# A change to a kernel

A Trainium2 kernel in raw Bass. Each change is traced through the code before it is run; then its result is given, and at the end why.

## The inputs

From the reference program:

~~~python
D_MODEL = 1024
BATCH = 1
SEQ = 1024
DEPTH = 1
MIX_WIDTH = D_MODEL
GDN_WIDTH = MIX_WIDTH // 2
GDN_HEAD_DIM = 64
GDN_HEADS = GDN_WIDTH // GDN_HEAD_DIM
GDN_CHUNK = 64
CONV_K = 5
SGU_WIDTH = MIX_WIDTH - GDN_WIDTH
SGU_GROUPS = 4
SGU_GROUP_DIM = SGU_WIDTH // SGU_GROUPS
SGU_CHUNK = 128
FF_DIM = 4 * D_MODEL
EPS = 1e-6
SPLIT_SIZES = (GDN_WIDTH, GDN_WIDTH, GDN_WIDTH, GDN_WIDTH,
               GDN_HEADS, GDN_HEADS, GDN_HEADS, GDN_HEADS,
               SGU_WIDTH, SGU_WIDTH)
SPLIT_POINTS = tuple(int(s) for s in np.cumsum(SPLIT_SIZES)[:-1])
IN_COLS = sum(SPLIT_SIZES)
_first_inputs = first_inputs
_narrow_inputs = first_inputs
CHUNK = 64
SSM_WIDTH = D_MODEL // 2
SSM_GROUP = 16
SSM_GROUPS = SSM_WIDTH // SSM_GROUP
SSM_STATE = 64
CONV_WIDTH = D_MODEL // 2
CONV_K_2 = 3
FFN_HIDDEN = ((8 * D_MODEL // 3 + 255) // 256) * 256
IN_COLS_2 = SSM_WIDTH + 3 * CONV_WIDTH + 2 * D_MODEL
ALPHA = (2.0 * DEPTH) ** 0.25
BETA = (8.0 * DEPTH) ** -0.25
def setup_inputs(seed=0):
    out = dict(first_inputs(seed))
    for name, value in second_inputs(seed + 1).items():
        if name != "x":
            out[name + "_2"] = value
    return out
def setup_inputs(seed=0):
    import zlib
    import numpy as np
    out = dict(_drawn_inputs(seed))
    spreads = {}
    factors = {'glu_b_2': 2.921}
    for name, (base, spread) in spreads.items():
        noise = np.random.default_rng([zlib.crc32(name.encode()), seed]).standard_normal(out[name].shape)
        drawn = base * np.exp(spread * noise) if base else spread * noise
        out[name] = __import__('jax').numpy.asarray(drawn.astype(out[name].dtype))
    for name, factor in factors.items():
        out[name] = (out[name] * factor).astype(out[name].dtype)
    return out
~~~

## The kernel

This version passes the check below. Parts that the changes do not touch are left out, as marked.

~~~python
from contextlib import ExitStack
import numpy as np
# ... lines 3 to 8 stand in the diff
P = 128
SEQ = 1024
D = 1024
NT = SEQ // P
KT = D // P
BANKS = 8
# ... lines 15 to 18 left out
FF = 4096
# ... lines 20 to 31 left out
F2_ROUNDS = F2 // 256
# ... lines 33 to 38 left out
LEVELS = 7
MASKS = 2 * LEVELS + 4
# ... lines 41 to 61 left out
G_MIXT = G_GDN + NT * GDN_ROUND
G_WOUT = G_MIXT + 8
G_NORM2 = G_WOUT + 16
G_FF = G_NORM2 + 16
FF_ROUND = 24
FF_ROUNDS = FF // 512
# ... lines 68 to 77 left out
G_WO = G_MRG + MRG_ROUNDS * MRG_ROUND
G_LN1 = G_WO + 16
G_F2 = G_LN1 + 16
F2_ROUND = 24
def build(nc, A, out, consts):
    with ExitStack() as ctx:
# ... lines 84 to 89 stand in the diff
            size = int(np.prod(shape))
            assert at + size <= WORDS
            v = sb[0:parts, at:at + size]
            if len(shape) == 2:
                v = v.rearrange("p (a b) -> p a b", b=shape[1])
# ... lines 95 to 100 stand in the diff
        ring = [area(AT_W, 8, 512), area(AT_W + 4096, 8, 512)]
        ring_wide = [area(AT_W, 4, 1024), area(AT_W + 4096, 4, 1024)]
        masks = area(AT_CONST, MASKS, P)
        ident, ones = masks[:, 2 * LEVELS + 2, :], masks[:, 2 * LEVELS + 3, :]
        at = AT_CONST + MASKS * P
# ... lines 106 to 108 left out
        ssum = area(at, NT)
        rstd = area(at + 8, NT)
        mean = area(at + 16, NT)
# ... lines 112 to 158 left out
        S = [area(gd + 2560 + 512 * d, HEADS, HD, parts=HD) for d in range(2)]
# ... lines 160 to 164 left out
        QTr = area(gd + 1024, HEADS, P, parts=HD)
        QdT = area(gd + 2048, HEADS, P, parts=HD)
# ... lines 167 to 174 stand in the diff
        YA = area(AT_WORK + 4096, WT, SEQ)
        M = area(AT_WORK + 8192, KT, SEQ)
        gT = area(AT_WORK + 8192, WT, SEQ)
        T2 = AT_WORK + 16384
        zp = [area(T2 + 1280 * b, 10 * P) for b in range(2)]
# ... lines 180 to 187 stand in the diff
        taps2 = area(at2 + 32, WT, 3)
        bias_now = area(at2 + 44, 2, 2)
# ... lines 190 to 247 left out
        full = [sem(f"full{b}") for b in range(BANKS)]
        drained = [sem(f"drained{b}") for b in range(BANKS)]
        consts_in = sem("consts_in")
        x_in = sem("x_in")
        slab_in = [sem(f"slab_in{b}") for b in range(2)]
# ... lines 253 to 257 left out
        norm_sums = sem("norm_sums")
# ... lines 259 to 282 left out
        gdn_over = sem("gdn_over")
# ... lines 284 to 289 stand in the diff
            g = start + k
            use = g // BANKS
            return g % BANKS, (use if i is None else i * (per // BANKS) + use)
        def wait_full(eng, start, k, i=None, per=0):
            b, use = where(start, k, i, per)
            eng.wait_ge(full[b], use + 1)
            return b
        def wait_drained(eng, start, k, i=None, per=0):
            b, use = where(start, k, i, per)
            eng.wait_ge(drained[b], use + 1)
        def wait_bank(eng, start, k, i=None, per=0):
            b, use = where(start, k, i, per)
# ... lines 302 to 307 stand in the diff
        last_f2 = G_F2 + (F2_ROUNDS - 1) * F2_ROUND
        w_in, w_out, w_ff1, w_ff2 = A["w_in"], A["w_out"], A["w_ff1"], A["w_ff2"]
# ... lines 310 to 319 left out
        def _(sp):
            xv = A["x"].rearrange("(p j) d -> p j d", j=NT)
            for h in range(2):
                sp.dma_start(X[:, 4 * h:4 * h + 4, :], xv[:, 4 * h:4 * h + 4, :]).then_inc(x_in, 16)
            sp.dma_start(gain, A["norm_mix"].partition_broadcast(P)).then_inc(gain_in, 16)
# ... lines 325 to 331 left out
            sp.dma_start(dt_row[:, 8:16], A["dt_bias_bwd"].partition_broadcast(P)).then_inc(consts_in, 16)
            sp.dma_start(alog_row[:, 0:8], A["a_log_fwd"].partition_broadcast(P)).then_inc(consts_in, 16)
            sp.dma_start(alog_row[:, 8:16], A["a_log_bwd"].partition_broadcast(P)).then_inc(consts_in, 16)
            sp.dma_start(wgate, w_in[:, 4 * GW:4 * GW + 32].rearrange("(k p) n -> p k n", p=P)).then_inc(wgate_in, 16)
            for n, c0 in enumerate(slab_cols):
                if n >= 2:
                    wait_full(sp, *slab_last[n - 2])
                sp.dma_start(ring[n % 2], w_in[:, c0:c0 + 512].rearrange("(k p) n -> p k n", p=P)
                             ).then_inc(slab_in[n % 2], 16)
                if n == 4:
                    wait_drained(sp, G_QKV, 47)
                    sp.dma_start(sgu_w, A["sgu_wT"].rearrange("g s t -> s g t")).then_inc(sguw_in, 16)
# ... lines 344 to 346 left out
            for h in range(2):
                sp.dma_start(ring[h], w_out[:, 512 * h:512 * h + 512].rearrange("(k p) n -> p k n", p=P)
# ... lines 349 to 361 stand in the diff
            wi2 = A["w_in_2"].rearrange("(k p) n -> p k n", p=P)
            wait_full(sp, last_ff, 7)
            sp.dma_start(ring[0], wi2[:, :, 0:512]).then_inc(slab_in[0], 16)
# ... lines 365 to 372 stand in the diff
            for dst, name in ((b_re, "b_re"), (b_im, "b_im"), (c_re, "c_re"), (c_im, "c_im")):
                sp.dma_start(dst, A[name]).then_inc(ssm_in, 16)
            sp.dma_start(iota, A["counts"].partition_broadcast(SSM_P)).then_inc(ssm_in, 16)
            sp.dma_start(d_row, A["ssm_d"].partition_broadcast(P)).then_inc(ssm_in, 16)
            sp.dma_start(u_row, A["b_in"].rearrange("(a n) -> a n", a=1)[0, 0:W2].partition_broadcast(P)).then_inc(ssm_in, 16)
            sp.wait_ge(norm_rows, 24)
            sp.dma_start(gain, A["ln1_g"].partition_broadcast(P)).then_inc(gain_in, 16)
            sp.dma_start(shift, A["ln1_b"].partition_broadcast(P)).then_inc(gain_in, 16)
# ... lines 381 to 386 left out
            sp.dma_start(ring[0], wi2[:, :, 1024:1536]).then_inc(slab_in[0], 16)
            wait_full(sp, G_HCB, 7)
            sp.dma_start(ring[1], wi2[:, :, 1536:2048]).then_inc(slab_in[1], 16)
            wait_full(sp, G_HCB, 15)
            sp.dma_start(ring[0][:, 0:4, :], A["glu_w"].rearrange("(k p) n -> p k n", p=P)).then_inc(slab_in[0], 16)
            wsv = A["w_ssm_out"].rearrange("(k p) (n c) -> p k n c", p=P, c=4)
            wcv = A["w_conv_out"].rearrange("(k p) (n c) -> p k n c", p=P, c=4)
            with sp.Fori(0, MRG_ROUNDS) as i:
                wait_full(sp, G_MRG - MRG_ROUND, 13, i, MRG_ROUND)
                sp.dma_start(ring[1][:, :, 0:256], wi2[:, :, bass.ds(i * 256 + 2048, 256)]).then_inc(slab_in[1], 16)
                sp.dma_start(ring[1][:, :, 256:512], wi2[:, :, bass.ds(i * 256 + 3072, 256)]).then_inc(slab_in[1], 16)
                wait_full(sp, G_MRG - MRG_ROUND, 15, i, MRG_ROUND)
                sp.dma_start(ring[0][:, 0:4, 0:256].rearrange("p k (n c) -> p k n c", c=4), wsv[:, :, bass.ds(i * 64, 64), :]).then_inc(slab_in[0], 16)
                sp.dma_start(ring[0][:, 0:4, 256:512].rearrange("p k (n c) -> p k n c", c=4), wcv[:, :, bass.ds(i * 64, 64), :]).then_inc(slab_in[0], 16)
# ... lines 401 to 403 left out
            sp.dma_start(ring[1], wov[:, :, 0:512]).then_inc(slab_in[1], 16)
            wait_full(sp, last_mrg, 15)
# ... lines 406 to 418 stand in the diff
            ov = out.rearrange("(p j) d -> p j d", j=NT)
            for j in range(NT):
                sp.wait_ge(ln_rows, 8 + j + 1)
                sp.dma_start(ov[:, j, :], X[:, j, :]).then_inc(out_done, 16)
            sp.wait_ge(out_done, 16 * NT)
        @block.tensor
        def _(pe):
# ... lines 426 to 497 left out
            with pe.Fori(0, NT) as i:
                for d in range(2):
# ... lines 500 to 517 left out
                    for n in range(2):
                        for h in range(2):
                            b = bank(3 + 2 * n + h)
                            for q in range(4):
                                at = 8 * n + 4 * h + q
# ... lines 523 to 602 left out
            for t in range(NT):
# ... lines 604 to 607 left out
                mm.then_inc(full[b], 1)
            for t in range(NT):
                wait_drained(pe, G_MIXT, t)
            for n in range(2):
                pe.wait_ge(slab_in[n], 16 * 4)
                row_tiles(n, G_WOUT, 8 * n, src=mixT)
# ... lines 614 to 639 stand in the diff
            def product(start, k0, out_ap, terms, i=None, per=0):
                b = wait_bank(pe, start, k0, i, per)
                for n, (lhs, rhs) in enumerate(terms):
                    mm = nc.tensor.matmul(out_ap(b), lhs, rhs, start=(n == 0), stop=(n == len(terms) - 1))
                mm.then_inc(full[b], 1)
            pe.wait_ge(slab_in[0], 16 * 13)
            row_tiles(0, G_U, 0)
            pe.wait_ge(ssm_pre, 1)
            with pe.Fori(0, SSM_ROUNDS) as i:
                def bank(k):
                    return wait_bank(pe, G_SSM, k, i, SSM_ROUND)
                pe.wait_ge(ssm_w, i + 1)
                for n, src in enumerate((wt_re, wt_im)):
# ... lines 653 to 656 left out
                    mm.then_inc(full[b], 1)
# ... lines 658 to 663 left out
                mm.then_inc(full[b], 1)
# ... lines 665 to 669 left out
                for n, wl in enumerate((wl_re, wl_im)):
# ... lines 671 to 676 left out
                    mm.then_inc(full[b], 1)
                pe.wait_ge(toep_in, i * 16 * SUB + 16 * SUB + 16)
                pe.wait_ge(ssm_state, i + 1)
                for n in range(2):
                    b = bank(6 + n)
                    for q in range(2):
# ... lines 683 to 685 left out
                        nc.tensor.matmul(o, d_re[:, g, :], v_re[:, g, SSM_C:SSM_C + P], start=False, stop=False)
                        mm = nc.tensor.matmul(o, d_im[:, g, :], v_im[:, g, SSM_C:SSM_C + P], start=False, stop=True)
                    mm.then_inc(full[b], 1)
            for n, slot in enumerate((1, 0, 1)):
                pe.wait_ge(slab_in[slot], 16 * (13 + (n + 1) // 2))
                for ft in range(4):
                    feature_tile(slot, ft, G_HCB, 8 * n + 2 * ft)
            for j in range(NT):
                b = wait_bank(pe, G_YT, j)
                for q in range(4):
                    mm = turn(ps[:, b, q * P:(q + 1) * P], U[:, j, q * P:(q + 1) * P])
                mm.then_inc(full[b], 1)
            pe.wait_ge(slab_in[0], 16 * 15)
            for j in range(NT):
                wait_drained(pe, G_YT, j)
            for ft in range(4):
                feature_tile(0, ft, G_GLU, 2 * ft, kts=4, src=gT)
            for k in range(8):
                wait_drained(pe, G_GLU, k)
            with pe.Fori(0, MRG_ROUNDS) as i:
                pe.wait_ge(slab_in[1], i * 32 + 16 * 16)
                pe.wait_ge(slab_in[0], i * 32 + 16 * 17)
                for ft in range(2):
                    for h in range(2):
                        hc = slice(512 * h, 512 * h + 512)
                        k0 = 4 * (2 * ft + h)
                        ca = slice(ft * P, ft * P + P)
                        cb = slice(256 + ft * P, 256 + ft * P + P)
                        for n, (slot, cols, src, kts) in enumerate(((1, ca, H, 8), (1, cb, H, 8),
                                                                    (0, ca, YA, 4), (0, cb, BZ, 4))):
                            product(G_MRG, k0 + n, lambda b: ps[:, b, :],
                                    [(ring[slot][:, k, cols], src[:, k, hc]) for k in range(kts)], i, MRG_ROUND)
            for k in range(3, 16, 4):
                wait_drained(pe, last_mrg, k)
            pe.wait_ge(merged_rows, 8 + 4 * MRG_ROUNDS)
            for n, slot in enumerate((1, 0)):
                pe.wait_ge(slab_in[slot], 16 * (23 if slot == 1 else 24))
                row_tiles(slot, G_WO, 8 * n, src=M)
            def ln_rows_to_features(start):
                for j in range(NT):
                    pe.wait_ge(ln_rows, j + 1)
                    for h in range(2):
                        b = wait_bank(pe, start, 2 * j + h)
                        for q in range(4):
                            k = 4 * h + q
                            mm = turn(ps[:, b, q * P:(q + 1) * P], X[:, j, k * P:(k + 1) * P])
                        mm.then_inc(full[b], 1)
# ... lines 733 to 755 stand in the diff
            def then(ins):
                ins.then_inc(act_step, 1)
                steps[0] += 1
                act.wait_ge(act_step, steps[0])
            def square_sums(src, waits):
                for j in range(NT):
                    waits(j)
                    nc.scalar.activation(xn[:, j, :], src[:, j, :], ACT.Square,
                                         accum_out=ssum[:, j:j + 1]).then_inc(norm_sums, 1)
            asked = [0]
            def root(n):
                asked[0] += 1
                act.wait_ge(root_ask, asked[0])
                nc.scalar.activation(rs_root[:, 0:n], rs_arg[:, 0:n], ACT.Sqrt).then_inc(root_done, 1)
            def copy_features(start, dst_of):
                for j in range(NT):
                    for h in range(2):
                        b = wait_full(act, start, 2 * j + h)
                        nc.scalar.copy(dst_of(j, h), ps[:, b, :].rearrange("p (k c) -> p k c", c=P)
                                       ).then_inc(drained[b], 1)
            def natural(j, h):
                return H[:, 4 * h:4 * h + 4, :].rearrange("p k (c j) -> p k c j", j=8)[:, :, :, j]
            def strided(j, h):
                return H[:, 4 * h:4 * h + 4, j * P:(j + 1) * P]
            square_sums(X, lambda j: act.wait_ge(x_in, 32))
# ... lines 781 to 857 left out
            for t in range(NT):
                b = wait_full(act, G_MIXT, t)
                nc.scalar.copy(mixT[:, 0:4, :].rearrange("p k (j c) -> p k j c", j=8)[:, :, :, 16 * t:16 * t + 16],
                               ps[:, b, :].rearrange("p (k c j) -> p k j c", c=16, j=8)).then_inc(drained[b], 1)
            def after_wout(j):
# ... lines 863 to 881 stand in the diff
            act.wait_ge(ssm_angle, 1)
            nc.scalar.activation(s_sin, s_th, ACT.Sin)
            nc.scalar.activation(s_half, s_th, ACT.Sin, scale=0.5).then_inc(ssm_sin, 1)
            with act.Fori(0, SSM_ROUNDS) as i:
                def drain(k, dst, parts, width):
# ... lines 887 to 898 left out
            for k in range(8):
                b = wait_full(act, G_HCB, k)
                nc.scalar.activation(BZ[:, k // 2, 512 * (k % 2):512 * (k % 2) + 512], ps[:, b, :], ACT.Identity,
                                     bias=bias_col[:, k // 2:k // 2 + 1]).then_inc(drained[b], 1)
# ... lines 903 to 912 left out
            with act.Fori(0, MRG_ROUNDS) as i:
                wait_drained(act, G_MRG - MRG_ROUND, 13, i, MRG_ROUND)
                nc.scalar.copy(bias_now[:, 0, :], bias_col[:, bass.ds(i * 2 + 12, 2)])
                nc.scalar.copy(bias_now[:, 1, :], bias_col[:, bass.ds(i * 2 + 20, 2)]).then_inc(bias_set, 1)
                act.wait_ge(bias_set, i + 1)
                for ft in range(2):
                    for h in range(2):
# ... lines 920 to 922 left out
                        for n in range(2):
                            b = wait_full(act, G_MRG, k0 + n, i, MRG_ROUND)
                            nc.scalar.activation(sig[2 * (r % 2) + n], ps[:, b, :], ACT.Sigmoid,
                                                 bias=bias_now[:, n, ft:ft + 1]
                                                 ).then_inc(drained[b], 1)
            def layer_sums(waits, count):
                for j in range(NT):
                    waits(j)
                    nc.scalar.activation(xn[:, j, :], X[:, j, :], ACT.Copy, accum_out=ssum[:, j:j + 1]
                                         ).then_inc(ln_sum, 1)
                act.wait_ge(ln_mean, count)
                act.wait_ge(ln_sum, count * NT)
                for j in range(NT):
                    nc.scalar.activation(xn[:, j, :], X[:, j, :], ACT.Square, bias=mean[:, j:j + 1],
                                         accum_out=rstd[:, j:j + 1]).then_inc(ln_sq, 1)
                root(NT)
                act.wait_ge(ln_sq, count * NT)
                act.wait_ge(ln_mean2, count)
                for j in range(NT):
                    nc.scalar.activation(xn[:, j, :], X[:, j, :], ACT.Identity, bias=ssum[:, j:j + 1],
                                         scale=rs_y[:, j:j + 1]).then_inc(ln_scaled, 1)
            def after_wo(j):
                if j == 0:
# ... lines 946 to 958 stand in the diff
            layer_sums(after_f2, 2)
        @block.vector
        def _(dve):
# ... lines 962 to 1185 left out
            for h in range(2):
                for t in range(NT):
                    b = wait_full(dve, G_WOUT, 8 * h + t)
                    V.tensor_tensor(X[:, t, 512 * h:512 * h + 512], xin[:, t, 512 * h:512 * h + 512], ps[:, b, :],
                                    ALU.add).then_inc(drained[b], 1)
            for t in range(NT):
# ... lines 1192 to 1203 stand in the diff
            dve.wait_ge(ssm_in, 16 * 10)
            mul, add, sub = ALU.mult, ALU.add, ALU.subtract
# ... lines 1206 to 1247 left out
            def power_rows(first, count, by):
                lo, hi = slice(1, 1 + count), slice(first, first + count)
# ... lines 1250 to 1446 left out
            def layer_rows(count):
                dve.wait_ge(ln_sum, count * NT)
                V.tensor_scalar(mean, ssum, -1.0 / D, None, mul).then_inc(ln_mean, 1)
                dve.wait_ge(ln_sq, count * NT)
                V.tensor_scalar(rs_arg[:, 0:NT], rstd, 1.0 / D, LN_EPS, mul, add).then_inc(root_ask, 1)
                inverse_root(NT)
                V.tensor_tensor(ssum, mean, rs_y[:, 0:NT], mul).then_inc(ln_mean2, 1)
                dve.wait_ge(gain_in, 16 * (3 + 2 * count))
                for j in range(NT):
                    dve.wait_ge(ln_scaled, (count - 1) * NT + j + 1)
                    then(V.tensor_tensor(X[:, j, :], xn[:, j, :], gain, mul))
                    V.tensor_tensor(X[:, j, :], X[:, j, :], shift, add).then_inc(ln_rows, 1)
            layer_rows(1)
            dve.wait_ge(ln_rows, 8)
            for j in range(NT):
# ... lines 1462 to 1478 stand in the diff
GDN_OWN = 12
SSM_OWN = 35
PI_IN = 3.1415925
def kernel(**inputs):
# ... lines 1483 to 1513 left out
    A = {n: nc.dram_tensor(f"in_{n}", a.shape, _mybir.dt.from_np(a.dtype), kind="ExternalInput").ap()
# ... lines 1515 to 1519 left out
~~~

## The check

Each version is built for the chip and then run in the instruction-level simulator with its race detector on. The run must end, and the outputs must be finite and agree with the reference within bounds. A version can fail by a data race, a semaphore race, a deadlock, NaN or inf, wrong values, a read of memory that it has not written, or a refusal by the build. The simulator fills memory that was never written with NaN and refuses most reads of bytes that still belong to an earlier tile.

## Change 1, to the kernel above

~~~diff
--- before.py
+++ after.py
@@ -3,6 +3,7 @@
 import concourse.bass as bass
 from concourse import mybir
 F32 = mybir.dt.float32
+F32R = mybir.dt.float32r
 ALU = mybir.AluOpType
 ACT = mybir.ActivationFunctionType
 AX_X = mybir.AxisListType.X
@@ -84,6 +85,7 @@
         def sem(name):
             return ctx.enter_context(nc.semaphore(name))
         WORDS = 52736
+        arena = (nc.sbuf_base + 31) // 32 * 32
         sb = ctx.enter_context(nc.sbuf_tensor("sb", [P, WORDS], F32))
         ps = ctx.enter_context(nc.psum_tensor("ps", [P, BANKS, 512], F32))
         def area(at, *shape, parts=P):
@@ -95,6 +97,12 @@
             elif len(shape) == 3:
                 v = v.rearrange("p (a b c) -> p a b c", b=shape[1], c=shape[2])
             return v
+        def split_area(name, at, *shape):
+            assert at + int(np.prod(shape)) <= WORDS
+            return nc.alloc_sbuf_tensor_at(name, [P, *shape], F32R, offset=arena + 4 * at)
+        def plain_area(name, at, *shape):
+            assert at + int(np.prod(shape)) <= WORDS
+            return nc.alloc_sbuf_tensor_at(name, [P, *shape], F32, offset=arena + 4 * at).ap()
         AT_X, AT_H, AT_W, AT_WORK, AT_CONST = 0, 8192, 16384, 24576, 46336
         X = area(AT_X, NT, D)
         H = area(AT_H, KT, SEQ)
@@ -167,8 +175,12 @@
         wT = area(gd + 3072, HEADS, P, parts=HD)
         mixT = H
         xin = area(AT_WORK, NT, D)
-        ffT = area(AT_WORK, 4, SEQ)
-        fft = [area(AT_WORK + 4096 + 512 * b, 512) for b in range(2)]
+        Hs = [split_area(f"H_{n}", AT_H + 8192 * q, KT, SEQ) for q, n in enumerate(("hi", "lo"))]
+        ffs = [split_area(f"ff_{n}", AT_WORK + 4096 * q, 4, SEQ) for q, n in enumerate(("hi", "lo"))]
+        ws = [[split_area(f"w{b}_{n}", AT_WORK + 8192 + 4096 * b + 2048 * q, 2048) for q, n in enumerate(("hi", "lo"))]
+              for b in range(2)]
+        wraw = [plain_area(f"wraw{b}", AT_WORK + 16384 + 2048 * b, 2048) for b in range(2)]
+        fft = [plain_area(f"fft{b}", AT_WORK + 20480 + 512 * b, 512) for b in range(2)]
         xn = area(AT_WORK + 8192, NT, D)
         BZ = area(AT_WORK, WT, SEQ)
         U = area(AT_WORK + 4096, NT, W2)
@@ -180,8 +192,12 @@
         d_row = area(T2 + 2560, W2)
         u_row = area(T2 + 3072, W2)
         sig = [area(T2 + 512 * b, 512) for b in range(4)]
-        hid = area(AT_WORK, 2, SEQ)
-        hg = [area(AT_WORK + 4096 + 512 * b, 512) for b in range(2)]
+        hids = [split_area(f"hid_{n}", AT_WORK + 2048 * q, 2, SEQ) for q, n in enumerate(("hi", "lo"))]
+        ws2 = [[split_area(f"v{b}_{n}", AT_WORK + 4096 + 4096 * b + 2048 * q, 2048) for q, n in enumerate(("hi", "lo"))]
+               for b in range(3)]
+        wraw2 = [plain_area(f"vraw{b}", AT_WORK + 16384 + 2048 * b, 2048) for b in range(3)]
+        hg = [plain_area(f"hg{b}", AT_WORK + 16384 + 6144 + 512 * b, 512) for b in range(2)]
+        assert AT_WORK + 16384 + 6144 + 1024 <= AT_CONST + 2 * LEVELS * P
         at2 = AT_CONST
         bias_col = area(at2, 28)
         glu_col = area(at2 + 28, WT)
@@ -284,6 +300,17 @@
         mix_rows = sem("mix_rows")
         xin_in = sem("xin_in")
         relu_done = sem("relu_done")
+        square_done = sem("square_done")
+        raw_in = [sem(f"raw_in{b}") for b in range(2)]
+        raw2_in = [sem(f"raw2_in{b}") for b in range(3)]
+        w_hi = sem("w_hi")
+        w_lo = sem("w_lo")
+        v_hi = sem("v_hi")
+        v_lo = sem("v_lo")
+        feat_hi = sem("feat_hi")
+        ff_hi = sem("ff_hi")
+        hid_f = sem("hid_f")
+        hid_hi = sem("hid_hi")
         out_done = sem("out_done")
         block = ctx.enter_context(nc.Block())
         def where(start, k, i=None, per=0):
@@ -302,6 +329,21 @@
             if i is not None or use > 0:
                 eng.wait_ge(drained[b], use)
             return b
+        HI_LO = ((0, 0), (0, 1), (1, 0))
+        FF_SLAB_END = (3, 7, 15, 23)
+        def ff_slab_done(eng, q, i):
+            start = G_FF if q >= 0 else G_FF - FF_ROUND
+            if isinstance(i, int):
+                if q >= 0 or i > 0:
+                    wait_full(eng, start + i * FF_ROUND, FF_SLAB_END[q])
+            else:
+                wait_full(eng, start, FF_SLAB_END[q], i, FF_ROUND)
+        def at_round(start, i, per):
+            return (start + i * per, {}) if isinstance(i, int) else (start, dict(i=i, per=per))
+        def rounds(eng, count, body):
+            with eng.Fori(0, count - 1) as i:
+                body(i, False)
+            body(count - 1, True)
         def strided_view(hview):
             return hview.rearrange("p k (c j) -> p k c j", j=8)
         last_mrg = G_MRG + (MRG_ROUNDS - 1) * MRG_ROUND
@@ -349,13 +391,30 @@
                              ).then_inc(slab_in[h], 16)
             wait_full(sp, G_NORM1, 15)
             sp.dma_start(gain, A["norm_ffn"].partition_broadcast(P)).then_inc(gain_in, 16)
-            w1v = w_ff1.rearrange("(k p) n -> p k n", p=P)
-            with sp.Fori(0, FF_ROUNDS) as i:
-                wait_full(sp, G_FF - FF_ROUND, 7, i, FF_ROUND)
-                sp.dma_start(ring[0], w1v[:, :, bass.ds(i * 512, 512)]).then_inc(slab_in[0], 16)
-                wait_full(sp, G_FF - FF_ROUND, 23, i, FF_ROUND)
-                sp.dma_start(ring_wide[1], w_ff2.rearrange("(r k p) n -> p r k n", k=4, p=P)[:, bass.ds(i, 1), :, :]
-                             ).then_inc(slab_in[1], 16)
+            w1v = w_ff1.rearrange("(k p) (r n) -> p k r n", p=P, n=256)
+            w2v = w_ff2.rearrange("(r k p) n -> p r k n", k=4, p=P)
+            def ff_load(q, i):
+                row = bass.ds(i, 1)
+                dst = wraw[q % 2]
+                if q < 2:
+                    src = w1v[:, :, bass.ds(i * 2 + q, 1), :]
+                    dst = dst.rearrange("p (k n) -> p k n", n=256)
+                else:
+                    src = w2v[:, row, :, 512 * (q - 2):512 * (q - 2) + 512]
+                    dst = dst.rearrange("p (k n) -> p k n", n=512)
+                sp.dma_start(dst, src).then_inc(raw_in[q % 2], 16)
+            def ff_loads(i, last):
+                for q in range(4):
+                    if isinstance(i, int) or q > -1:
+                        sp.wait_ge(w_lo, i * 4 + q + 1)
+                    if q < 2:
+                        ff_load(q + 2, i)
+                    elif not last:
+                        ff_load(q - 2, i + 1)
+            wait_full(sp, G_WOUT, 15)
+            ff_load(0, 0)
+            ff_load(1, 0)
+            rounds(sp, FF_ROUNDS, ff_loads)
             wait_full(sp, G_NORM2, 15)
             sp.dma_start(gain, A["norm_final"].partition_broadcast(P)).then_inc(gain_in, 16)
             last_ff = G_FF + (FF_ROUNDS - 1) * FF_ROUND
@@ -365,8 +424,8 @@
             sp.dma_start(bias_col, A["bias_col"]).then_inc(b2_in, 16)
             sp.dma_start(glu_col, A["glu_col"]).then_inc(b2_in, 16)
             sp.dma_start(taps2, A["conv_taps_2"].rearrange("p (t k) -> p t k", k=3)).then_inc(b2_in, 16)
+            sp.dma_start(ring[1], wi2[:, :, 512:1024]).then_inc(slab_in[1], 16)
             wait_full(sp, last_ff, 23)
-            sp.dma_start(ring[1], wi2[:, :, 512:1024]).then_inc(slab_in[1], 16)
             sp.dma_start(s_lr, A["lam_re"]).then_inc(ssm_in, 16)
             sp.dma_start(s_li, A["lam_im"]).then_inc(ssm_in, 16)
             sp.dma_start(s_x, A["log_dt"].partition_broadcast(SSM_P)).then_inc(ssm_in, 16)
@@ -406,13 +465,27 @@
             sp.dma_start(ring[0], wov[:, :, 512:1024]).then_inc(slab_in[0], 16)
             wgv = A["w_gate"].rearrange("(k p) n -> p k n", p=P)
             wuv = A["w_up"].rearrange("(k p) n -> p k n", p=P)
+            wgv = A["w_gate"].rearrange("(k p) (r n) -> p k r n", p=P, n=P)
+            wuv = A["w_up"].rearrange("(k p) (r n) -> p k r n", p=P, n=P)
             wdv = A["w_down"].rearrange("(r k p) n -> p r k n", k=2, p=P)
-            with sp.Fori(0, F2_ROUNDS) as i:
-                wait_full(sp, G_F2 - F2_ROUND, 7, i, F2_ROUND)
-                sp.dma_start(ring[1][:, :, 0:256], wgv[:, :, bass.ds(i * 256, 256)]).then_inc(slab_in[1], 16)
-                sp.dma_start(ring[1][:, :, 256:512], wuv[:, :, bass.ds(i * 256, 256)]).then_inc(slab_in[1], 16)
-                wait_full(sp, G_F2 - F2_ROUND, 23, i, F2_ROUND)
-                sp.dma_start(ring_wide[0][:, 0:2, :], wdv[:, bass.ds(i, 1), :, :]).then_inc(slab_in[0], 16)
+            def f2_load(q, i):
+                if q < 2:
+                    dst = wraw2[q].rearrange("p (k n) -> p k n", n=256)
+                    for n, src in enumerate((wgv, wuv)):
+                        sp.dma_start(dst[:, :, P * n:P * n + P], src[:, :, bass.ds(i * 2 + q, 1), :]
+                                     ).then_inc(raw2_in[q], 16)
+                else:
+                    sp.dma_start(wraw2[2].rearrange("p (k n) -> p k n", n=D), wdv[:, bass.ds(i, 1), :, :]
+                                 ).then_inc(raw2_in[2], 16)
+            def f2_loads(i, last):
+                for q in range(3):
+                    sp.wait_ge(v_lo, i * 3 + q + 1)
+                    if not last:
+                        f2_load(q, i + 1)
+            wait_drained(sp, G_LN1, 15)
+            for q in range(3):
+                f2_load(q, 0)
+            rounds(sp, F2_ROUNDS, f2_loads)
             sp.wait_ge(ln_rows, 8)
             sp.dma_start(gain, A["ln2_g"].partition_broadcast(P)).then_inc(gain_in, 16)
             sp.dma_start(shift, A["ln2_b"].partition_broadcast(P)).then_inc(gain_in, 16)
@@ -614,26 +687,33 @@
             rows_to_features(G_NORM2, xn)
             for k in range(8, 16):
                 wait_drained(pe, G_NORM2, k)
-            with pe.Fori(0, FF_ROUNDS) as i:
-                pe.wait_ge(slab_in[0], i * 16 + 16 * 5)
+            def split_product(out_ap, stationary, moving, kts):
+                for k in range(kts):
+                    for n, (a, c) in enumerate(HI_LO):
+                        mm = nc.tensor.matmul(out_ap, stationary(a, k), moving(c, k), start=(k == 0 and n == 0),
+                                              stop=(k == kts - 1 and n == 2))
+                return mm
+            def ff_round(i, last):
+                start, at = at_round(G_FF, i, FF_ROUND)
                 for ft in range(4):
-                    for h in range(2):
-                        b = wait_bank(pe, G_FF, 2 * ft + h, i, FF_ROUND)
-                        for k in range(KT):
-                            mm = nc.tensor.matmul(ps[:, b, :], ring[0][:, k, ft * P:(ft + 1) * P],
-                                                  H[:, k, h * 512:h * 512 + 512], start=(k == 0), stop=(k == KT - 1))
-                        mm.then_inc(full[b], 1)
-                pe.wait_ge(slab_in[1], i * 16 + 16 * 5)
+                    if ft % 2 == 0:
+                        pe.wait_ge(w_lo, i * 4 + ft // 2 + 1)
+                    wv = [w.ap().rearrange("p (k n) -> p k n", n=256) for w in ws[ft // 2]]
+                    for h in range(2):
+                        b = wait_bank(pe, start, 2 * ft + h, **at)
+                        cols = slice((ft % 2) * P, (ft % 2) * P + P)
+                        split_product(ps[:, b, :], lambda a, k: wv[a][:, k, cols],
+                                      lambda a, k: Hs[a][:, k, h * 512:h * 512 + 512], KT).then_inc(full[b], 1)
                 for k in range(8):
-                    wait_drained(pe, G_FF, k, i, FF_ROUND)
-                for t in range(NT):
-                    for h in range(2):
-                        b = wait_bank(pe, G_FF, 8 + 2 * t + h, i, FF_ROUND)
-                        for k in range(4):
-                            mm = nc.tensor.matmul(ps[:, b, :], ffT[:, k, t * P:(t + 1) * P],
-                                                  ring_wide[1][:, k, h * 512:h * 512 + 512],
-                                                  start=(k == 0), stop=(k == 3))
-                        mm.then_inc(full[b], 1)
+                    wait_drained(pe, start, k, **at)
+                for h in range(2):
+                    pe.wait_ge(w_lo, i * 4 + 2 + h + 1)
+                    wv = [w.ap().rearrange("p (k n) -> p k n", n=512) for w in ws[h]]
+                    for t in range(NT):
+                        b = wait_bank(pe, start, 8 + 8 * h + t, **at)
+                        split_product(ps[:, b, :], lambda a, k: ffs[a][:, k, t * P:(t + 1) * P],
+                                      lambda a, k: wv[a][:, k, :], 4).then_inc(full[b], 1)
+            rounds(pe, FF_ROUNDS, ff_round)
             rows_to_features(G_NORM3, X)
             for k in range(8, 16):
                 wait_drained(pe, G_NORM3, k)
@@ -733,23 +813,26 @@
             ln_rows_to_features(G_LN1)
             for k in range(8, 16):
                 wait_drained(pe, G_LN1, k)
-            with pe.Fori(0, F2_ROUNDS) as i:
-                pe.wait_ge(slab_in[1], i * 32 + 16 * 25)
+            def f2_round(i, last):
+                start, at = at_round(G_F2, i, F2_ROUND)
                 for ft in range(2):
-                    for h in range(2):
-                        hc = slice(512 * h, 512 * h + 512)
+                    pe.wait_ge(v_lo, i * 3 + ft + 1)
+                    wv = [w.ap().rearrange("p (k n) -> p k n", n=256) for w in ws2[ft]]
+                    for h in range(2):
                         for n in range(2):
-                            cols = slice(256 * n + ft * P, 256 * n + ft * P + P)
-                            product(G_F2, 4 * ft + 2 * h + n, lambda b: ps[:, b, :],
-                                    [(ring[1][:, k, cols], H[:, k, hc]) for k in range(KT)], i, F2_ROUND)
-                pe.wait_ge(slab_in[0], i * 16 + 16 * 25)
+                            b = wait_bank(pe, start, 4 * ft + 2 * h + n, **at)
+                            split_product(ps[:, b, :], lambda a, k: wv[a][:, k, P * n:P * n + P],
+                                          lambda a, k: Hs[a][:, k, 512 * h:512 * h + 512], KT).then_inc(full[b], 1)
+                pe.wait_ge(v_lo, i * 3 + 3)
                 for k in range(1, 8, 2):
-                    wait_drained(pe, G_F2, k, i, F2_ROUND)
+                    wait_drained(pe, start, k, **at)
+                wv = [w.ap().rearrange("p (k n) -> p k n", n=D) for w in ws2[2]]
                 for t in range(NT):
                     for h in range(2):
-                        product(G_F2, 8 + 2 * t + h, lambda b: ps[:, b, :],
-                                [(hid[:, k, t * P:(t + 1) * P], ring_wide[0][:, k, 512 * h:512 * h + 512])
-                                 for k in range(2)], i, F2_ROUND)
+                        b = wait_bank(pe, start, 8 + 2 * t + h, **at)
+                        split_product(ps[:, b, :], lambda a, k: hids[a][:, k, t * P:(t + 1) * P],
+                                      lambda a, k: wv[a][:, k, 512 * h:512 * h + 512], 2).then_inc(full[b], 1)
+            rounds(pe, F2_ROUNDS, f2_round)
         @block.scalar
         def _(act):
             steps = [0]
@@ -863,19 +946,42 @@
                 wait_drained(act, G_WOUT, 8 + j)
             square_sums(X, after_wout)
             root(NT)
-            copy_features(G_NORM2, strided)
-            with act.Fori(0, FF_ROUNDS) as i:
+            def round_features(start, count):
+                for j in range(NT):
+                    for h in range(2):
+                        b = wait_full(act, start, 2 * j + h)
+                        nc.scalar.copy(Hs[0][:, 4 * h:4 * h + 4, j * P:(j + 1) * P],
+                                       ps[:, b, :].rearrange("p (k c) -> p k c", c=P)).then_inc(feat_hi, 1)
+            def round_slab(q, i):
+                act.wait_ge(raw_in[q % 2], i * 32 + 16 * (q // 2 + 1))
+                ff_slab_done(act, q - 2, i)
+                nc.scalar.copy(ws[q % 2][0].ap(), wraw[q % 2]).then_inc(w_hi, 1)
+            round_features(G_NORM2, 0)
+            round_slab(0, 0)
+            def ff_round(i, last):
+                start, at = at_round(G_FF, i, FF_ROUND)
                 for k in range(8):
-                    b = wait_full(act, G_FF, k, i, FF_ROUND)
-                    if k >= 2:
-                        pass
+                    b = wait_full(act, start, k, **at)
+                    if isinstance(i, int) or k >= 2:
+                        wait_drained(act, start, k - 2, **at)
+                    else:
+                        wait_drained(act, start - FF_ROUND, 6 + k, **at)
                     nc.scalar.activation(fft[k % 2], ps[:, b, :], ACT.Relu).then_inc(relu_done, 1)
                     act.wait_ge(relu_done, i * 8 + k + 1)
-                    nc.scalar.activation(ffT[:, k // 2, (k % 2) * 512:(k % 2) * 512 + 512], fft[k % 2],
-                                         ACT.Square).then_inc(drained[b], 1)
+                    nc.scalar.activation(fft[k % 2], fft[k % 2], ACT.Square).then_inc(square_done, 1)
+                    if k in (0, 4):
+                        round_slab(1 + k // 4, i)
+                for h in range(2):
+                    wait_full(act, start, 8 + 8 * h, **at)
+                    if h == 0:
+                        round_slab(3, i)
+                    elif not last:
+                        round_slab(0, i + 1)
+            rounds(act, FF_ROUNDS, ff_round)
+            last_ff = G_FF + (FF_ROUNDS - 1) * FF_ROUND
             def after_ff(j):
                 for h in range(2):
-                    wait_drained(act, G_FF + (FF_ROUNDS - 1) * FF_ROUND, 8 + 2 * j + h)
+                    wait_drained(act, last_ff, 8 + 8 * h + j)
             square_sums(X, after_ff)
             root(NT)
             copy_features(G_NORM3, strided)
@@ -946,13 +1052,30 @@
                     for t in range(NT):
                         wait_drained(act, G_WO, 8 + t)
             layer_sums(after_wo, 1)
-            copy_features(G_LN1, strided)
-            with act.Fori(0, F2_ROUNDS) as i:
+            round_features(G_LN1, 1)
+            def round_slab2(q, i, waited=True):
+                act.wait_ge(raw2_in[q], i * (32 if q < 2 else 16) + (32 if q < 2 else 16))
+                nc.scalar.copy(ws2[q][0].ap(), wraw2[q]).then_inc(v_hi, 1)
+            for q in range(3):
+                round_slab2(q, 0)
+            def f2_round(i, last):
+                start, at = at_round(G_F2, i, F2_ROUND)
                 for q in range(4):
-                    b = wait_full(act, G_F2, 2 * q, i, F2_ROUND)
+                    b = wait_full(act, start, 2 * q, **at)
                     if q >= 2:
-                        wait_drained(act, G_F2, 2 * q - 3, i, F2_ROUND)
+                        wait_drained(act, start, 2 * q - 3, **at)
+                    else:
+                        wait_drained(act, start - F2_ROUND, 5 + 2 * q, **at)
                     nc.scalar.activation(hg[q % 2], ps[:, b, :], ACT.Silu).then_inc(drained[b], 1)
+                    act.wait_ge(hid_f, i * 4 + q + 1)
+                    nc.scalar.copy(hids[0][:, q // 2, 512 * (q % 2):512 * (q % 2) + 512], hg[q % 2]).then_inc(hid_hi, 1)
+                if not last:
+                    for q in range(3):
+                        wait_full(act, start, (3, 7, 23)[q], **at)
+                        if q == 2:
+                            pass
+                        round_slab2(q, i + 1)
+            rounds(act, F2_ROUNDS, f2_round)
             def after_f2(j):
                 for h in range(2):
                     wait_drained(act, last_f2, 8 + 2 * j + h)
@@ -1192,12 +1315,41 @@
                 for h in range(2):
                     wait_drained(dve, G_WOUT, 8 * h + t)
             rms_rows(X, xn, 2)
-            with dve.Fori(0, FF_ROUNDS) as i:
-                for t in range(NT):
-                    for h in range(2):
-                        b = wait_full(dve, G_FF, 8 + 2 * t + h, i, FF_ROUND)
+            def rest_features(start, count):
+                for j in range(NT):
+                    for h in range(2):
+                        dve.wait_ge(feat_hi, 16 * count + 2 * j + h + 1)
+                        b = wait_full(dve, start, 2 * j + h)
+                        part = (slice(None), slice(4 * h, 4 * h + 4), slice(j * P, (j + 1) * P))
+                        V.tensor_tensor(Hs[1][part], ps[:, b, :].rearrange("p (k c) -> p k c", c=P),
+                                        Hs[0][part].bitcast(F32), ALU.subtract).then_inc(drained[b], 1)
+            def rest_slab(q, i):
+                dve.wait_ge(w_hi, i * 4 + q + 1)
+                V.tensor_tensor(ws[q % 2][1].ap(), wraw[q % 2], ws[q % 2][0].ap().bitcast(F32), ALU.subtract
+                                ).then_inc(w_lo, 1)
+            rest_features(G_NORM2, 0)
+            rest_slab(0, 0)
+            def ff_round(i, last):
+                start, at = at_round(G_FF, i, FF_ROUND)
+                for k in range(8):
+                    dve.wait_ge(square_done, i * 8 + k + 1)
+                    part = (slice(None), k // 2, slice((k % 2) * 512, (k % 2) * 512 + 512))
+                    V.tensor_copy(ffs[0][part], fft[k % 2]).then_inc(ff_hi, 1)
+                    dve.wait_ge(ff_hi, i * 8 + k + 1)
+                    V.tensor_tensor(ffs[1][part], fft[k % 2], ffs[0][part].bitcast(F32), ALU.subtract
+                                    ).then_inc(drained[where(start, k)[0]], 1)
+                    if k in (0, 4):
+                        rest_slab(1 + k // 4, i)
+                for h in range(2):
+                    for t in range(NT):
+                        b = wait_full(dve, start, 8 + 8 * h + t, **at)
                         xs = X[:, t, 512 * h:512 * h + 512]
                         V.tensor_tensor(xs, xs, ps[:, b, :], ALU.add).then_inc(drained[b], 1)
+                        if t == 0 and h == 0:
+                            rest_slab(3, i)
+                        elif t == 0 and not last:
+                            rest_slab(0, i + 1)
+            rounds(dve, FF_ROUNDS, ff_round)
             for k in range(8, 24):
                 wait_drained(dve, G_FF + (FF_ROUNDS - 1) * FF_ROUND, k)
             rms_rows(X, X, 3)
@@ -1462,17 +1614,32 @@
                 wait_full(dve, G_LN1, 2 * j + 1)
                 ins = V.tensor_scalar(X[:, j, :], X[:, j, :], ALPHA, None, mul)
             then(ins)
-            with dve.Fori(0, F2_ROUNDS) as i:
+            rest_features(G_LN1, 1)
+            def rest_slab2(q, i):
+                dve.wait_ge(v_hi, i * 3 + q + 1)
+                V.tensor_tensor(ws2[q][1].ap(), wraw2[q], ws2[q][0].ap().bitcast(F32), sub).then_inc(v_lo, 1)
+            for q in range(3):
+                rest_slab2(q, 0)
+            def f2_round(i, last):
+                start, at = at_round(G_F2, i, F2_ROUND)
                 for q in range(4):
-                    wait_drained(dve, G_F2, 2 * q, i, F2_ROUND)
-                    b = wait_full(dve, G_F2, 2 * q + 1, i, F2_ROUND)
-                    V.tensor_tensor(hid[:, q // 2, 512 * (q % 2):512 * (q % 2) + 512], hg[q % 2], ps[:, b, :], mul
-                                    ).then_inc(drained[b], 1)
+                    wait_drained(dve, start, 2 * q, **at)
+                    b = wait_full(dve, start, 2 * q + 1, **at)
+                    V.tensor_tensor(hg[q % 2], hg[q % 2], ps[:, b, :], mul).then_inc(hid_f, 1)
+                    dve.wait_ge(hid_hi, i * 4 + q + 1)
+                    part = (slice(None), q // 2, slice(512 * (q % 2), 512 * (q % 2) + 512))
+                    V.tensor_tensor(hids[1][part], hg[q % 2], hids[0][part].bitcast(F32), sub).then_inc(drained[b], 1)
                 for t in range(NT):
-                    for h in range(2):
-                        b = wait_full(dve, G_F2, 8 + 2 * t + h, i, F2_ROUND)
+                    if not last and t == 1:
+                        for q in range(2):
+                            rest_slab2(q, i + 1)
+                    for h in range(2):
+                        b = wait_full(dve, start, 8 + 2 * t + h, **at)
                         xs = X[:, t, 512 * h:512 * h + 512]
                         V.tensor_tensor(xs, xs, ps[:, b, :], add).then_inc(drained[b], 1)
+                if not last:
+                    rest_slab2(2, i + 1)
+            rounds(dve, F2_ROUNDS, f2_round)
             for k in range(8, 24):
                 wait_drained(dve, last_f2, k)
             layer_rows(2)
~~~

### Trace

1. The hunks, in order.
 - F32R dtype; `arena`; helpers `split_area` and `plain_area`, which place named tensors over `sb` at word offsets.
 - `Hs`, `ffs`, `ws`, `wraw`, `fft` replace `ffT`; `hids`, `ws2`, `wraw2`, `hg` replace `hid`.
 - New semaphores `square_done`, `raw_in`, `raw2_in`, `w_hi`, `w_lo`, `v_hi`, `v_lo`, `feat_hi`, `ff_hi`, `hid_f`, `hid_hi`; helpers `ff_slab_done`, `at_round`, `rounds`.
 - SP: the FF loads go to `wraw` on `raw_in` instead of `ring` on `slab_in`; the ring[1] load of `wi2[512:1024]` moves earlier; the F2 loads go to `wraw2` on `raw2_in`.
 - PE: three-term split products in FF and F2; in FF the second product now runs h outside t.
 - ACT: rounded copies, slab rounding, squares in place, a changed `after_ff`, F2 equivalents.
 - DVE: rests (value minus rounded part), the slab rests, new accumulation order.

2. Layout, in words relative to AT_WORK = 24576. FF phase: ffs 0–8192; ws[0] hi 8192–10240 and lo 10240–12288; ws[1] hi 12288–14336 and lo 14336–16384; wraw 16384–20480; fft 20480–21504. AT_CONST sits at 21760, so fft ends below it. F2 phase: hids 0–4096, ws2 4096–16384, wraw2 16384–22528, hg 22528–23552. Absolute end 48128; the assert's right side is 46336 + 14·128 = 48128, so it holds. `ident` starts at 46336 + 16·128 = 48384 and survives. `xn` is unchanged: `area(AT_WORK + 8192, NT, D)`, words 8192–16384. It therefore covers ws[0] and ws[1] exactly, row j on 8192 + 1024j. H_lo is at 16384 absolute, over both rings.

3. Are the first users of the overlays ordered? `round_features` waits G_NORM2 banks, which PE issues after the w_out products that read the ring and H; the Trainium skill says matmuls complete in program order. `round_slab(0, 0)` writes ws[0] over `xn` after `wait_full(act, G_NORM2, 15)`, when every transpose of `xn` is finished. Closed by that wait.

4. Operand legality: the PSUM inputs of `rest_features` are one per instruction, the other being `Hs[0][part].bitcast(F32)` in SBUF. ACT and DVE read the same bank in turn, since DVE waits `feat_hi` at 16·count + 2j + h + 1. The skill's collision rule is respected. Each product stays at 512 columns, one bank. No listed rule is broken. The PE reads of the hi and lo parts follow the DVE write through `w_lo`, `v_lo` or `drained`.

5. FF rounds, slab chain. Round 0: slab 0 gives w_lo = 1, PE does k 0–3. At k = 0 ACT rounds slab 1 (raw_in[1] ≥ 16), DVE makes w_lo = 2, PE does k 4–7. At k = 4 slab 2 goes into ws[0] after `FF_SLAB_END[0]` = k 3 is full; w_lo = 3. After full k 8, slab 3 goes into ws[1] after k 7; w_lo = 4; PE starts h = 1. After full k 16 slab 0 of round 1 goes into ws[0] after k 15. SP's load q+2 waits w_lo = 4i+q+1, after both readers of `wraw`. Round 3: slab 1 needs raw_in[1] ≥ 112 and w_lo 14 results. Last round 7 has no next load. The chain has no cycle.

6. `fft` reuse: for k = 0, 1 ACT waits `wait_drained(act, start - FF_ROUND, 6 + k)`, the previous round's DVE rest for that buffer; for k ≥ 2 it waits k − 2. `ffs` is rewritten only after a full bank of the next round's first product, behind all second-product matmuls. Those accesses are ordered.

7. What happens when FF ends and `square_sums(X, after_ff)` writes `xn` over ws? The write is `nc.scalar.activation(xn[:, j, :], src[:, j, :], ACT.Square, ...)`, after `wait_drained(act, last_ff, 8 + 8 * h + j)`. For j = 0 it waits k 8 and k 16. Row 0 lies on ws[0] hi, whose last reader is k 15; in-order completion on PE makes that safe. Rows 1–3 also lie on ws[0].

8. Row j = 4 lies on 12288–13312, inside ws[1] hi. Its waits are k 12 and k 20. In the last round PE runs h = 1 as k 16–23, each t doing `split_product(... lambda a, k: wv[a][:, k, :], 4)` with wv over ws[1]. k 21, 22 and 23 (t = 5, 6, 7) read ws[1] hi rows, words 12288–13312 included (k = 0, 1 of the slab). Is there another wait on ACT that covers k 23? The loop's last ACT waits are `wait_full(act, start, 8 + 8 * h)`, i.e. k 8 and k 16, then `after_ff`. Drained k 20 depends on full k 20 only. Nothing orders the j = 4 write against the matmuls of k 21–23. Row 5 against k 22, 23 and row 6 against k 23 repeat it. PE need not stand still either: bank 5 for k 21 only needs its k 13 drain. The former layout kept weights in the ring, away from `xn`, so the old row-by-row wait was enough there. This is an unordered read and write of the same SBUF bytes, on every schedule.

9. SP's moved ring[1] load comes after `wait_full(sp, last_ff, 7)`; H_lo is read only by the first product, k 0–7. That closes.

10. Counts on `slab_in`. The removed FF loop raised each of slab_in[0] and slab_in[1] eight times, from 16·4 to 16·12. The kept line `pe.wait_ge(slab_in[0], 16 * 13)` precedes `row_tiles(0, G_U, 0)`. Now w_out leaves 16·4 and the `wi2[:, :, 0:512]` load makes 16·5. A further ring[0] load, `wi2[:, :, 1024:1536]`, would make 16·6; the next SP step is `wait_full(sp, G_HCB, 7)`, needing PE past this point. Lines 381 to 386 are left out, but the old counts (13 for U, 14 for the next slot-0 slab) leave no room for extra increments there. 96 at most is below 208: PE stops for ever at G_U.

11. F2: `layer_sums(after_f2, 2)` writes `xn` rows 4–7 over ws2[2] (12288–16384) with only row j's banks waited for, so the pattern of step 8 recurs. It is never reached.

12. Ranking. Two faults are certain: the unordered ACT write of `xn[:, 4, :]` over ws[1] in the tail of FF, and the starved `slab_in[0]` wait at G_U. G_NORM3 needs the norm fed by those same square sums, and PE reaches the G_U wait after G_NORM3. The race is therefore executed before the hang can show, and a race detector that is on should report it first. Forecast: a data race between ACT's square and PE's reads of ws[1], with the deadlock behind it.

Verdict before the run: it fails with a data race (chance of passing: 2 in 100).

### Result

The version failed with a data race.

~~~text
RaceCondition: Single-core race (core 0)
WRITE(sb) without proper synchronization with prior op READ(w1_hi_55) which is PE instruction #7737, but this WRITE is only synchronized with PE instructions through #7724.
Prior Instruction I-3125 :  PE Matmult wait:S[drained7]>=153 out=[dt.float32@ps_set+3584:[[4096, 128], [1, 512]]] in=[dt.float32r@w1_hi_55_set:[[2048, 128], [1, 512]], dt.float32r@ff_hi_51_set+768:[[4096, 128], [1, 128]]] start_tensor_calc=True stop_tensor_calc=False tile_size=(128, 128) tile_position=(0, 0) 
Current Instruction I-5504 : ACT Activation wait:S[drained5]>=154 out=[dt.float32@sb_set+36864:[[52736, 128], [1, 1024]], dt.float32@sb_set+50692:[[52736, 128], [1, 1]]] in=[dt.float32@sb_set+4096:[[52736, 128], [1, 1024]], 0, 1, 0] func=ActivationFunctionType.Square  update:S[norm_sums]++1
~~~

## Trying a fix

Step 8 found this race: the message's ACT write at 36864 is row j = 4, after drained5 >= 154 (k 20); PE's w1_hi read at ff_hi + 768 is t = 6, k 22. Waiting for full k 23 cures it. Steps 11 and 10 name its twin in `after_f2` and stale `slab_in` counts.

~~~diff
--- before.py
+++ after.py
@@ -723,5 +723,5 @@
                     mm = nc.tensor.matmul(out_ap(b), lhs, rhs, start=(n == 0), stop=(n == len(terms) - 1))
                 mm.then_inc(full[b], 1)
-            pe.wait_ge(slab_in[0], 16 * 13)
+            pe.wait_ge(slab_in[0], 16 * 5)
             row_tiles(0, G_U, 0)
             pe.wait_ge(ssm_pre, 1)
@@ -768,5 +768,5 @@
                     mm.then_inc(full[b], 1)
             for n, slot in enumerate((1, 0, 1)):
-                pe.wait_ge(slab_in[slot], 16 * (13 + (n + 1) // 2))
+                pe.wait_ge(slab_in[slot], 16 * (5 + (n + 1) // 2))
                 for ft in range(4):
                     feature_tile(slot, ft, G_HCB, 8 * n + 2 * ft)
@@ -776,5 +776,5 @@
                     mm = turn(ps[:, b, q * P:(q + 1) * P], U[:, j, q * P:(q + 1) * P])
                 mm.then_inc(full[b], 1)
-            pe.wait_ge(slab_in[0], 16 * 15)
+            pe.wait_ge(slab_in[0], 16 * 7)
             for j in range(NT):
                 wait_drained(pe, G_YT, j)
@@ -784,6 +784,6 @@
                 wait_drained(pe, G_GLU, k)
             with pe.Fori(0, MRG_ROUNDS) as i:
-                pe.wait_ge(slab_in[1], i * 32 + 16 * 16)
-                pe.wait_ge(slab_in[0], i * 32 + 16 * 17)
+                pe.wait_ge(slab_in[1], i * 32 + 16 * 8)
+                pe.wait_ge(slab_in[0], i * 32 + 16 * 9)
                 for ft in range(2):
                     for h in range(2):
@@ -800,5 +800,5 @@
             pe.wait_ge(merged_rows, 8 + 4 * MRG_ROUNDS)
             for n, slot in enumerate((1, 0)):
-                pe.wait_ge(slab_in[slot], 16 * (23 if slot == 1 else 24))
+                pe.wait_ge(slab_in[slot], 16 * (15 if slot == 1 else 16))
                 row_tiles(slot, G_WO, 8 * n, src=M)
             def ln_rows_to_features(start):
@@ -981,4 +981,5 @@
             last_ff = G_FF + (FF_ROUNDS - 1) * FF_ROUND
             def after_ff(j):
+                wait_full(act, last_ff, 23)
                 for h in range(2):
                     wait_drained(act, last_ff, 8 + 8 * h + j)
@@ -1078,4 +1079,5 @@
             rounds(act, F2_ROUNDS, f2_round)
             def after_f2(j):
+                wait_full(act, last_f2, 23)
                 for h in range(2):
                     wait_drained(act, last_f2, 8 + 2 * j + h)
@@ -1611,9 +1613,9 @@
             layer_rows(1)
             dve.wait_ge(ln_rows, 8)
+            rest_features(G_LN1, 1)
             for j in range(NT):
                 wait_full(dve, G_LN1, 2 * j + 1)
                 ins = V.tensor_scalar(X[:, j, :], X[:, j, :], ALPHA, None, mul)
             then(ins)
-            rest_features(G_LN1, 1)
             def rest_slab2(q, i):
                 dve.wait_ge(v_hi, i * 3 + q + 1)
~~~

In-order PE makes full k 23 cover every slab read before `square_sums(X, after_ff)` or `layer_sums(after_f2, 2)` writes `xn`. Each later `slab_in` count drops by the eight removed loads. A further deadlock is closed: DVE waited for full k 9 of G_LN1 while PE needed k 1 drained by DVE's later `rest_features`, so that call moves first. The risk lies in left-out users of `slab_in` or of the T2 words that now hold `wraw`; the F2 chain counts close on paper. Chance of passing: 82 in 100.

The patched version passed the check.

The run confirms that the patched version passes (not run on a chip); it tests no hunk alone. The patch cures the race with more order than needed: with the full k 23 wait at j = 0, rows 0 to 3 wait too, though their words are last read by k 15 in FF and k 7 in F2. Their overlap with the last products is given up. Waiting only from j = 4 would do.

## Why change 1 failed

The rule comes from the code and the message: ACT may overwrite bytes only after every PE read of them, whichever row of `X` those reads belong to.

In the kernel before the change the FF weights lay in the ring, away from `xn`, so waiting for each row's own drains was enough.

A chip would be harmed too: squares could replace weights in use, and the Trainium skill calls unsynchronised access to one memory a real hazard.

The trace in hindsight. The forecast was right. Step 8 decided it.

One side remark there is false: "bank 5 for k 21". The message has k 22 writing at +3584, which is bank 7, so k 21 uses bank 6, and bank 5 is k 20's. The trace took `G_FF` for a multiple of 8; its value rests on left-out lines.

Step 6 is also inexact for the last round: there `isinstance(i, int)` holds, so k = 0 and 1 wait through `k - 2` for the previous round's k 22 and 23, not `6 + k`; DVE drains those later, so the order still holds.

The trace missed the deadlock at G_LN1, where `rest_features(G_LN1, 1)` came too late to drain the banks; no run showed it, and the patched version moves that call earlier.

Step 10's starved wait and step 11's F2 race were never shown by a run either. The patched version has neither, through `16 * 5` and the full k 23 wait in `after_f2`.

To carry over. When operands move into a region that another engine uses as scratch, check each scratch write against the last read or write of exactly those bytes by any engine, not only against the drain of its own row.
